# A change to a kernel

A Trainium2 kernel in raw Bass. Each change is traced through the code before it is run; then its result is given, and at the end why.

## The inputs

From the reference program:

~~~python
D_MODEL = 1024
BATCH = 1
SEQ = 512
DEPTH = 1
CHUNK = 64
Q_BLOCK = 128
HEAD_DIM = 64
N_DIFF_HEADS = 4
N_SB_HEADS = 8
DIFF_WIDTH = N_DIFF_HEADS * 2 * HEAD_DIM
SB_WIDTH = N_SB_HEADS * HEAD_DIM
MIX_WIDTH = DIFF_WIDTH + SB_WIDTH
IN_WIDTH = 3 * MIX_WIDTH
D_FF = 4 * D_MODEL
ROPE_THETA = 10000.0
NORM_EPS = 1e-6
N_MOD = 6
DEPTH_2 = 2
N_MIXERS = 2
EXPAND = 2
D_INNER = EXPAND * D_MODEL
CONV_WIDTH = 31
CONV_IN_PROJ = 3 * D_INNER
RET_HEADS = 4
RET_QK_DIM = D_MODEL // RET_HEADS
RET_V_DIM = D_INNER // RET_HEADS
RET_IN_PROJ = 2 * RET_HEADS * RET_QK_DIM + 2 * D_INNER
CHUNK_2 = 128
ROPE_BASE = 10000.0
EPS = 1e-6
N_CONV_LAYERS = (DEPTH_2 + 1) // 2
N_RET_LAYERS = DEPTH_2 // 2
_first_inputs = second_inputs
_narrow_inputs = second_inputs
M_HEADS = 8
M_DQK = 64
M_DV = 128
M_QK = M_HEADS * M_DQK
M_V = M_HEADS * M_DV
M_CONV = 4
S_HEADDIM = 64
S_INNER = D_MODEL
S_HEADS = S_INNER // S_HEADDIM
S_GROUPS = 4
S_STATE = 128
S_CONV = 4
D_FF_3 = 2752
FFN_CONV = 3
def setup_inputs(seed=0):
    out = dict(first_inputs(seed))
    for name, value in second_inputs(seed + 1).items():
        if name != "x":
            out[name + "_2"] = value
    for name, value in third_inputs(seed + 2).items():
        if name != "x":
            out[name + "_3"] = value
    return out
def setup_inputs(seed=0):
    import zlib
    import numpy as np
    out = dict(_drawn_inputs(seed))
    spreads = {}
    factors = {'mix_norm_g': 3.235, 'lambda_q1': 5.858, 'lambda_k2': 8.0, 'diff_subln_g': 4.43}
    for name, (base, spread) in spreads.items():
        noise = np.random.default_rng([zlib.crc32(name.encode()), seed]).standard_normal(out[name].shape)
        drawn = base * np.exp(spread * noise) if base else spread * noise
        out[name] = __import__('jax').numpy.asarray(drawn.astype(out[name].dtype))
    for name, factor in factors.items():
        out[name] = (out[name] * factor).astype(out[name].dtype)
    return out
~~~

## The kernel

This version passes the check below. Parts that the changes do not touch are left out, as marked.

~~~python
import math
from contextlib import ExitStack, contextmanager
import concourse.bass as bass
import numpy as np
from concourse import mybir
F32 = mybir.dt.float32
F32R = mybir.dt.float32r
I32 = mybir.dt.int32
ALU = mybir.AluOpType
ACT = mybir.ActivationFunctionType
AX_X = mybir.AxisListType.X
ds = bass.ds
P = 128
S = 512
NB = S // P
D = 1024
KC = D // P
TW = 256
# ... lines 19 to 26 left out
S_HEADS, S_GROUPS, S_CONV = 16, 4, 4
# ... lines 28 to 30 left out
CONST_SQ = ["ident", "ones", "rot", "diff_mask", "strict", "strict_neg", "neg_upper", "neg_ones", "causal_neg"]
EXP_AND_LOG = "natural_log_exp_and_others"
def constants():
# ... lines 34 to 43 left out
    sq = {
# ... lines 45 to 54 left out
    squares = np.concatenate([sq[n] for n in CONST_SQ], 1)
    inv = (1.0 / (f(10000.0) ** (np.arange(0, 64, 2, dtype=f) / f(64)))).astype(f)
    ang = np.arange(S, dtype=f)[None, :] * np.tile(inv, 4)[:, None]
    rope = np.stack([np.cos(ang.astype(np.float64)), np.sin(ang.astype(np.float64))], 1).astype(f)
# ... lines 59 to 71 left out
    for _ in range(3):
# ... lines 73 to 81 left out
def col(st, name, c, rows=P):
    return st.params[0:rows, st.col0[name] + c:st.col0[name] + c + 1]
FINISHED, CURRENT = [], []
SEMS_OF = {}
# ... lines 86 to 98 left out
        self.ctx, self.programs, self.inner = ctx, {}, []
# ... lines 100 to 110 left out
    ctx = ExitStack()
    met, = sems(nc, ctx, name, "met")
    part = Part(ctx)
# ... lines 114 to 121 left out
    part.follow = follow
    return part
def zeroing(steps, passed=None):
    part = Part(ExitStack())
    done = [s for step in steps if isinstance(step, Part) for s in SEMS_OF.get(id(step.ctx), [])]
    @part.sync
    def _(sp):
        if passed:
            sp.wait_ge(*passed)
        for s in done:
            sp.sem_clear(s)
# ... lines 133 to 137 left out
    for n, part in enumerate(parts):
        before = meeting(nc, f"{name}{n}")
# ... lines 140 to 148 left out
        def _(sp):
            for s in FINISHED:
                sp.sem_clear(s)
        for part in parts:
# ... lines 153 to 156 left out
    for part in parts:
# ... lines 158 to 161 left out
def load_parts(nc, st, t):
    ctx = ExitStack()
# ... lines 164 to 170 left out
    moves, r, st.col0 = [], 0, {}
# ... lines 172 to 174 left out
        st.col0[name] = r
# ... lines 176 to 211 left out
    part, behind_norm, beside_weights, columns, lam_part = (Part(c) for c in (ctx, *(ExitStack() for _ in range(4))))
    part.c_act = c_act
    part.first_turned = turned, 1
    @part.sync
    def _(sp):
        sp.dma_start(xt, t["x"][0].rearrange("(b p) n -> p b n", p=P)).then_inc(x_in, 16)
    @part.scalar
    def _(act):
        act.dma_start(st.small[:, 8:8 + KC], t["c"][0].rearrange("(k p) -> p k", p=P)).then_inc(c_in, 16)
        act.dma_start(st.squares[:, :, :].rearrange("p s n -> p (s n)"), t["squares"]).then_inc(squares_in, 16)
        act.wait_ge(cleared, 1)
        for dst, src in first_moves:
            act.dma_start(dst, src).then_inc(first_rows_in, 16)
        for dst, src in other_moves[:AT_ONCE]:
            act.dma_start(dst, src).then_inc(rows_in, 16)
# ... lines 227 to 233 left out
    def _(act):
        for dst, src in other_moves[AT_ONCE:AT_ONCE + BEHIND_NORM]:
            act.dma_start(dst, src).then_inc(rows_in, 16)
    @beside_weights.sync
    def _(sp):
        sp.wait_ge(cleared, 1)
        for dst, src in other_moves[AT_ONCE + BEHIND_NORM:]:
            sp.dma_start(dst, src).then_inc(rows_in, 16)
# ... lines 242 to 252 left out
    def _(act):
        act.wait_ge(lam_done, 1)
        act.activation(st.small[:, 2:4], st.small[:, 0:2], ACT.Exp).then_inc(lam_done, 1)
    @part.gpsimd
    def _(pool):
        pool.memset(rows.rearrange("p s n -> p (s n)"), 0.0).then_inc(cleared, 1)
    @part.tensor
    def _(pe):
        pe.wait_ge(squares_in, 16)
        pe.wait_ge(x_in, 16)
        for c in range(KC):
            if c >= 4:
                pe.wait_ge(x_out, c - 3)
            for b in range(NB):
                mm = pe.transpose(st.PS[:, c % 4, b * P:(b + 1) * P], xt[:, b, c * P:(c + 1) * P], st.ident)
            mm.then_inc(xt_turned, 1)
        pe.wait_ge(first_rows_in, 16 * len(first_moves))
        pe.transpose(st.PS[:, 7, 0:P], rows[:, 0, :], st.ident).then_inc(turned, 1)
    @part.vector
    def _(dve):
        for e, c in st.eps.items():
            ins = dve.memset(c, e)
        ins.then_inc(params_out, 1)
    @columns.tensor
    def _(pe):
        pe.wait_ge(rows_in, 16 * len(other_moves))
        for s in range(1, 8):
            mm = pe.transpose(st.PS[:, 4 + (s - 1) // 4, (s - 1) % 4 * P:(s - 1) % 4 * P + used[s]],
                              rows[0:used[s], s, :], st.ident[0:used[s], 0:used[s]])
        mm.then_inc(turned, 1)
    @columns.scalar
    def _(act):
        act.wait_ge(turned, 2)
        act.activation(st.params[:, P:5 * P], st.PS[:, 4, :], ACT.Copy)
        act.activation(st.params[:, 5 * P:n_rows], st.PS[:, 5, 0:tail_rows], ACT.Copy).then_inc(params_out, 1)
    @lam_part.vector
# ... lines 289 to 295 stand in the diff
        dve.drain()
        dve.tensor_reduce(st.small[:, 0:1], lam[:, 4, :], AX_X, ALU.add)
        dve.tensor_reduce(st.small[:, 1:2], lam[:, 5, :], AX_X, ALU.add).then_inc(lam_done, 1)
        dve.wait_ge(lam_done, 2)
        dve.tensor_tensor(st.small[:, 4:5], st.small[:, 3:4], st.small[:, 2:3], ALU.subtract)
        dve.drain()
        dve.tensor_scalar(st.neg_lam, st.small[:, 4:5], -LAMBDA_INIT, None, ALU.add)
        dve.tensor_scalar(st.subln, col(st, "diff_subln_g", 0), 1.0 - LAMBDA_INIT, None, ALU.mult)
    part.eps_in = params_out, 1
    return part, behind_norm, beside_weights, columns, lam_part
def modulation_parts(nc, st, t, c_act, first_turned, norm_sum):
    ctx = ExitStack()
# ... lines 308 to 314 left out
    first = 2 * D // TW
    later = 6 * D // TW - first
# ... lines 317 to 320 left out
    odd_sum = st.extra[:, 0, 0:TW]
    w = t["ada_w"][0].rearrange("(k p) n -> p k n", p=P)
    part, rest, later_v = (Part(c) for c in (ctx, ExitStack(), ExitStack()))
    assert later % N == 0
    def load(sp, slot, s, turn, c0):
        sp.wait_ge(free[s], turn + 1)
        sp.sem_inc(asked, 1)
        sp.dma_start(slot, w[:, :, ds(c0, TW)]).then_inc(landed[s], 16)
    @part.sync
    def _(sp):
        for n in range(first):
            load(sp, SLOT(n % N), n % N, n // N, n * TW)
        sp.wait_ge(free[0], rounds + 1)
# ... lines 334 to 340 left out
    def _(pool):
        for s in range(N):
            pool.nop().then_inc(free[s], 1)
# ... lines 344 to 378 left out
    def _(dve):
        dve.wait_ge(c_act, 1)
        for k, n in enumerate(by_dve):
            dve.wait_ge(landed[n % N], 16 * (n // N) + 16)
            accumulate(dve, SLOT(n % N), sums[:, 2 * k, :], sums[:, 2 * k + 1, :])
            dve.drain().then_inc(added, 1)
            dve.sem_inc(free[n % N], 1)
# ... lines 386 to 393 left out
    def _(dve):
        dve.wait_ge(*first_turned)
        dve.tensor_copy(st.params[:, 0:P], st.PS[:, 7, 0:P])
        dve.wait_ge(by_pe, 1)
        dve.drain()
        bias_and_gain(dve, 0, 2 * KC, 0, "mix_norm_g")
    @later_v.vector
    def _(dve):
        dve.drain()
        with dve.Fori(0, later // N) as i:
            for s in range(N):
                dve.wait_ge(landed[s], i * 16 + 16 * (rounds + 1))
                even = later_sums[:, ds(i * N + s, 1), :]
                accumulate(dve, LATER_SLOT(s)[:, :, :], even.rearrange("p a n -> p (a n)"), odd_sum)
                dve.drain().then_inc(free[s], 1)
                dve.tensor_tensor(even.rearrange("p a n -> p (a n)"), even.rearrange("p a n -> p (a n)"), odd_sum, ALU.add)
                dve.drain().then_inc(later_added, 1)
# ... lines 411 to 413 left out
        def _(pe):
            pe.wait_ge(later_added, n1)
            for n in range(n0, n1):
                for b in range(2):
                    mm = pe.matmul(st.PS[:, 6, 2 * (first + n) + b:2 * (first + n) + b + 1],
                                   later_sums[:, n, b * P:(b + 1) * P], st.ones[:, 0:1], start=True, stop=True)
            mm.then_inc(later_summed, 1)
# ... lines 421 to 425 left out
    def _(dve):
        dve.wait_ge(later_summed, len(later_pe))
        bias_and_gain(dve, 2 * KC, 6 * KC, 1, "ffn_norm_g")
    part.second_slot_free = second_slot_free
    first_slot_read = free[0], rounds + 1 + later // N
    return part, rest, load_later, later_v, later_pe, later_end, first_slot_read
def norm_part(nc, st, name, src, width, eps, gain, shift=None, out=None, split=None, centre=False,
              silu=False, times=None, tmp=None, scratch=None, src_ready=None, banks=(4, 5), banks_free=None):
    ctx = ExitStack()
    n = len(src)
    squared, added, rstd_in, scaled = sems(nc, ctx, name, "squared added rstd scaled")
    total, centred = sems(nc, ctx, name, "total centred") if centre else [None, None]
    silued, timed = sems(nc, ctx, name, "silued timed") if silu else [None] * 2
    hi_in, lo_in = sems(nc, ctx, name, "hi lo") if split else [None, None]
    scratch = st.spare[:, 0:6, :] if scratch is None else scratch
    mean, rstd = (scratch[:, k, :] for k in (4, 5))
    NSQ = 4
    TOTAL, SUMSQ = (st.PS[:, k, :] for k in banks)
    sq = scratch[:, 0:NSQ, :]
    y = out or tmp or src
    shift_after = bool(shift and out and not silu)
    part = Part(ctx)
    part.out_ready = lambda c: (scaled, c + 1)
    part.ready = lambda k: (lo_in, k + 1)
    @part.tensor
    def _(pe):
        if banks_free:
            pe.wait_ge(*banks_free())
        if centre:
            for c in range(n):
                pe.wait_ge(*src_ready(c))
                mm = pe.matmul(TOTAL, st.ones, src[c], start=(c == 0), stop=(c == n - 1))
            mm.then_inc(total, 1)
        for c in range(n):
            pe.wait_ge(squared, c + 1)
            pe.matmul(SUMSQ, st.ones, sq[:, c % NSQ, :], start=(c == 0), stop=(c == n - 1)).then_inc(added, 1)
    @part.scalar
    def _(act):
        act.drain()
        for c in range(n):
            if centre:
                act.wait_ge(centred, c + 1)
            elif src_ready:
                act.wait_ge(*src_ready(c))
            if c >= NSQ:
                act.wait_ge(added, c - NSQ + 1)
            act.activation(sq[:, c % NSQ, :], src[c], ACT.Square).then_inc(squared, 1)
# ... lines 473 to 475 left out
        act.activation(rstd, sq[:, 0, :], ACT.Exp, scale=-0.5).then_inc(rstd_in, 1)
        def hi(c):
            if times:
                act.wait_ge(timed, c + 1)
            if shift and not silu and not out:
                act.activation(split[0][c], y[c], ACT.Identity, bias=shift[c]).then_inc(hi_in, 1)
            else:
                act.activation(split[0][c], y[c], ACT.Copy).then_inc(hi_in, 1)
        LAG = 3 if silu else 0
        for c in range(n + LAG):
            if c < n and (silu or split or shift_after):
                act.wait_ge(scaled, c + 1)
# ... lines 488 to 495 left out
    def _(dve):
        dve.drain()
        if centre:
# ... lines 499 to 501 left out
            for c in range(n):
                dve.tensor_tensor(src[c], src[c], mean, ALU.subtract).then_inc(centred, 1)
        dve.wait_ge(rstd_in, 1)
        b_folded = shift and not silu and not out
        def lo(c):
            dve.wait_ge(hi_in, c + 1)
            dve.scalar_tensor_tensor(split[1][c], y[c], shift[c] if b_folded else 0.0,
                                     split[0][c].bitcast(F32), ALU.add, ALU.subtract).then_inc(lo_in, 1)
        MULT, LO = 2, (5 if times else 3)
        dve.drain()
        for c in range(n + LO):
            if c < n:
                dve.scalar_tensor_tensor(y[c], src[c], gain[c], rstd, ALU.mult, ALU.mult).then_inc(scaled, 1)
# ... lines 515 to 520 left out
def first_norm_parts(nc, st, src, eps, gain, shift, hi, lo, tmp, scratch, eps_in):
    ctx = ExitStack()
    squared, added, rstd_in, scaled, hi_in, lo_in = sems(nc, ctx, "n1", "squared added rstd scaled hi lo")
    sums, apply = Part(ctx), Part(ExitStack())
    SUMSQ, rstd = st.PS[:, 5, :], scratch[:, 5, :]
    def norm_sum(pe, c):
        pe.wait_ge(squared, c + 1)
        pe.matmul(SUMSQ, st.ones, scratch[:, c % 4, :], start=(c == 0), stop=(c == KC - 1)).then_inc(added, 1)
    @sums.scalar
    def _(act):
        act.drain()
        for c in range(KC):
            if c >= 4:
                act.wait_ge(added, c - 3)
            act.activation(scratch[:, c % 4, :], src[c], ACT.Square).then_inc(squared, 1)
        act.wait_ge(added, KC)
        act.wait_ge(*eps_in)
        act.activation(scratch[:, 0, :], SUMSQ, ACT.Ln, bias=st.eps_col(eps), scale=1.0 / D)
        act.drain()
        act.activation(rstd, scratch[:, 0, :], ACT.Exp, scale=-0.5).then_inc(rstd_in, 1)
    @apply.scalar
    def _(act):
        for c in range(KC):
            act.wait_ge(scaled, c + 1)
            act.activation(hi[c], tmp[c], ACT.Identity, bias=shift[c]).then_inc(hi_in, 1)
    @apply.vector
    def _(dve):
        def low(c):
            dve.wait_ge(hi_in, c + 1)
            dve.scalar_tensor_tensor(lo[c], tmp[c], shift[c], hi[c].bitcast(F32),
                                     ALU.add, ALU.subtract).then_inc(lo_in, 1)
        dve.wait_ge(rstd_in, 1)
        dve.drain()
        for c in range(KC + 2):
            if c < KC:
                dve.scalar_tensor_tensor(tmp[c], src[c], gain[c], rstd, ALU.mult, ALU.mult).then_inc(scaled, 1)
# ... lines 557 to 559 left out
class EarlyNorm:
    def __init__(self, nc, st, name, src_seg, eps, gain, split, shift=None, inner=None, scratch=19):
        self.nc, self.st, self.src, self.eps, self.gain, self.split = nc, st, src_seg, eps, gain, split
        self.shift, self.inner = shift, inner
        self.ctx = ExitStack()
# ... lines 565 to 571 left out
        A = st.A
# ... lines 573 to 576 left out
        self.sq = [[A[:, scratch + 2 + 2 * k + j, :] for j in range(2)] for k in range(n)]
# ... lines 578 to 582 left out
        src_seg.after = self.after_tile
        self.part = Part(self.ctx)
# ... lines 585 to 594 left out
    def scalar(self, act):
        st, X = self.st, self.st.X
        def squares(c):
            act.wait_ge(*self.src.result_ready(c))
# ... lines 599 to 605 left out
            ins.then_inc(self.squared, 1)
        def raw(c):
            act.activation(self.RH[c], X[:, c, :], ACT.Copy, scale=self.gain[c]).then_inc(self.raw_hi, 1)
# ... lines 609 to 624 left out
        act.activation(self.rstd, self.acc[0], ACT.Exp, scale=-0.5).then_inc(self.rstd_in, 1)
        act.activation(self.wide, self.acc[0], ACT.Exp, scale=-0.5).then_inc(self.rstd_in, 1)
        if self.inner:
            act.activation(self.inner[2], self.acc[1], ACT.Exp, scale=-0.5).then_inc(self.rstd_in, 1)
        for c in range(8):
            act.wait_ge(self.made, c + 1)
            y = st.PS[:, 4 + c % 2, :]
            if self.shift:
                act.activation(self.split[0][c], y, ACT.Identity, bias=self.shift[c]).then_inc(self.hi_in, 1)
            else:
                act.activation(self.split[0][c], y, ACT.Copy).then_inc(self.hi_in, 1)
        for c in range(8 * bool(self.inner)):
            act.activation(X[:, c, :], X[:, c, :], ACT.Copy, scale=self.inner[3][c]).then_inc(self.gained, 1)
    def raw_low(self, dve, c):
        dve.wait_ge(self.raw_hi, c + 1)
        dve.scalar_tensor_tensor(self.RL[c], self.st.X[:, c, :], self.gain[c], self.RH[c].bitcast(F32),
                                 ALU.mult, ALU.subtract).then_inc(self.raw_lo, 1)
    def after_tile(self, dve, i, p):
        for c in (4 * i + 2 * p, 4 * i + 2 * p + 1):
# ... lines 644 to 646 left out
            if c:
                dve.wait_ge(self.squared, c + 1)
# ... lines 649 to 652 left out
    def vector(self, dve):
        st, X = self.st, self.st.X
# ... lines 655 to 665 left out
        dve.wait_ge(self.rstd_in, 1)
        def low(c):
            dve.wait_ge(self.hi_in, c + 1)
# ... lines 669 to 696 left out
        st = self.st
# ... lines 698 to 712 left out
class CentredNorm:
    def __init__(self, nc, st, name, src_seg, eps, gain, bias, split, pre=None):
        self.st, self.src, self.gain, self.bias, self.split, self.pre = st, src_seg, gain, bias, split, pre
        self.eps = eps * pre[1] if pre else eps
        self.ctx = ExitStack()
# ... lines 718 to 724 left out
        self.sq = [spare(3 + k) for k in range(4)]
        self.own = [spare(7), spare(9), spare(8), spare(9), spare(8), spare(9), spare(10), spare(11)]
        self.TOTAL, self.SUMSQ = st.PS[:, 4, :], st.PS[:, 5, :]
        src_seg.after = self.after_tile
        self.part = Part(self.ctx)
# ... lines 730 to 745 left out
    def tensor(self, pe):
# ... lines 747 to 749 left out
        for c in (6, 7):
            pe.wait_ge(*((self.gained, c + 1) if self.pre else self.src.result_ready(c)))
# ... lines 752 to 756 left out
        for c in range(KC):
            pe.wait_ge(self.squared, c + 1)
            pe.matmul(self.SUMSQ, ones, self.sq[c % 4], start=(c == 0 and not self.pre),
                      stop=(c == KC - 1)).then_inc(self.summed, 1)
    def scalar(self, act):
        st, X = self.st, self.st.X
        act.drain()
        for c in range(KC if self.pre else 0):
            act.wait_ge(*self.src.result_ready(c))
# ... lines 766 to 770 left out
        for c in range(KC):
# ... lines 772 to 774 left out
            act.activation(self.sq[c % 4], X[:, c, :], ACT.Square).then_inc(self.squared, 1)
        act.wait_ge(self.summed, KC)
        act.activation(self.sq[0], self.SUMSQ, ACT.Ln, bias=st.eps_col(self.eps), scale=1.0 / D)
        act.drain()
        act.activation(self.rstd, self.sq[0], ACT.Exp, scale=-0.5).then_inc(self.rstd_in, 1)
        for c in range(KC):
            act.wait_ge(self.scaled, c + 1)
            act.activation(self.split[0][c], X[:, c, :], ACT.Identity, bias=self.bias[c]).then_inc(self.hi_in, 1)
# ... lines 783 to 785 left out
    def vector(self, dve):
# ... lines 787 to 790 left out
        for c in range(KC):
            dve.tensor_tensor(X[:, c, :], X[:, c, :], self.mean, ALU.subtract).then_inc(self.centred, 1)
        dve.wait_ge(self.rstd_in, 1)
        dve.drain()
        def low(c):
            dve.wait_ge(self.hi_in, c + 1)
            dve.scalar_tensor_tensor(self.split[1][c], X[:, c, :], self.bias[c], self.split[0][c].bitcast(F32),
                                     ALU.add, ALU.subtract).then_inc(self.lo_in, 1)
        for c in range(KC + 2):
            if c < KC:
                dve.scalar_tensor_tensor(X[:, c, :], X[:, c, :], self.gain[c], self.rstd,
                                         ALU.mult, ALU.mult).then_inc(self.scaled, 1)
# ... lines 803 to 808 left out
def split_part(nc, st, name, src, hi, lo):
    ctx = ExitStack()
    made, hi_in, lo_in = sems(nc, ctx, name, "made hi lo")
    part = Part(ctx)
    part.ready = lambda k: (lo_in, k + 1)
    @part.scalar
    def _(act):
        act.wait_ge(made, 1)
        for c in range(len(src)):
            act.activation(hi[c], src[c], ACT.Copy).then_inc(hi_in, 1)
    @part.vector
    def _(dve):
        dve.drain().then_inc(made, 1)
        for c in range(len(src)):
            dve.wait_ge(hi_in, c + 1)
            dve.tensor_tensor(lo[c], src[c], hi[c].bitcast(F32), ALU.subtract).then_inc(lo_in, 1)
# ... lines 825 to 828 left out
        self.halves = halves
# ... lines 830 to 832 left out
class Seg:
# ... lines 834 to 850 left out
    def result_ready(self, chunk):
# ... lines 852 to 860 left out
def tiles(w, rhs, n, col0, act=None, dve=None, **more):
    order, halves = more.pop("order", None), more.pop("halves", None)
    if n == 1:
        s = Seg(w, rhs, 1, [Phase(col0, act, dve, order)], **more)
    else:
        s = Seg(w, rhs, n // 2, [Phase(col0 + p * TW, act, dve, order, halves=halves) for p in range(2)], **more)
    return s
# ... lines 868 to 885 left out
def weights_part(nc, st, name, steps):
    ctx = ExitStack()
# ... lines 888 to 912 left out
        before = sum((g.base + q) % 2 == slot for q in range(p))
# ... lines 914 to 922 left out
    part = Part(ctx)
    part.inner = [g for g in steps if isinstance(g, Part)]
# ... lines 925 to 942 left out
    def _(dve):
        def seg(g):
# ... lines 945 to 949 left out
            for t, turn, slot, i, p in seg_tiles(dve, g):
# ... lines 951 to 962 left out
                if ph.halves:
                    ins.then_inc(made, 1)
                    hi, lo = (h[:, ds(i * 4 + 2 * p, 2), :] for h in ph.halves)
# ... lines 966 to 1001 left out
    def _(pe):
        pe.nop().then_inc(multiplied, SLOTS)
        def seg(g):
            parts = kparts(g)
            for t, turn, slot, i, p in seg_tiles(pe, g):
# ... lines 1007 to 1010 left out
                hi, lo = g.rhs
# ... lines 1012 to 1077 left out
def to_chunks(st, c0, func=ACT.Copy, scale=1.0, step=4):
    def act(e, acc, i, p):
        return e.activation(st.A[:, ds(i * step + (c0 + 2 * p), 2), :], acc, func, scale=scale)
    return act
def to_tokens(view):
    def act(e, acc, i, p):
        return e.activation(view[:, :, ds(i * (2 * TW) + p * TW, TW)],
# ... lines 1085 to 1094 left out
def add_to_x(st, gate=None, x_scale=1.0):
# ... lines 1096 to 1103 left out
        return ins
    return dve
def chunks(t, a, n):
    return [t[:, a + c, :] for c in range(n)]
def rope_parts(nc, st, t, tables_free, groups=((0, 4, 1), (5, 2, 6), (3, 7))):
    ctx = ExitStack()
# ... lines 1110 to 1116 stand in the diff
    def _(sp):
        sp.wait_ge(*tables_free)
        sp.dma_start(st.spare[:, 0:2, :], t["rope"]).then_inc(tables_in, 16)
    def group(chunks_of):
        part = Part(ExitStack())
# ... lines 1122 to 1129 stand in the diff
            dve.wait_ge(tables_in, 16)
            for c in chunks_of:
                dve.wait_ge(rotated, ORDER.index(c) + 1)
                dve.tensor_tensor(SINED(c), ROTATED(c), sin, ALU.mult).then_inc(by_sin, 1)
                dve.tensor_tensor(st.A[:, c, :], st.A[:, c, :], cos, ALU.mult)
            dve.drain()
            for c in chunks_of:
                dve.tensor_tensor(st.A[:, c, :], st.A[:, c, :], SINED(c), ALU.add).then_inc(done, 1)
            dve.drain()
        return part
    return tables, [group(g) for g in groups], lambda h: (done, max(ORDER.index(h), ORDER.index(4 + h)) + 1)
def attention_part(nc, st, rope_done, hi, lo):
    ctx = ExitStack()
    (scored, maxed, exped, weighted, turned, wt_copied, summed, squared, ss_in, rstd_in, head_out) = sems(
        nc, ctx, "diff", "scored maxed exped weighted turned wt_copied summed squared ss rstd head_out")
    z_in, logged, sp_in, joined, suffixed, a_in, pv_done, pair_out, opened, hi_in, lo_in = sems(
        nc, ctx, "stick", "z logged softplus joined suffixed a pv pair_out opened hi lo")
# ... lines 1147 to 1151 left out
    SQ, LN, RSTD = st.A[:, 30, :], st.spare[:, 0, :], st.A[:, 31, :]
# ... lines 1153 to 1166 left out
    part = Part(ctx)
    part.ready = lambda k: (lo_in, SPLIT.index(k) + 1)
    part.k_order = SPLIT
    part.first_head_done = head_out, 1
    @part.tensor
    def _(pe):
# ... lines 1173 to 1182 left out
        def turn(n):
# ... lines 1184 to 1187 left out
            if qb == 1 and h:
                pe.wait_ge(rstd_in, h)
# ... lines 1190 to 1192 left out
        def weigh(n):
            h, qb = divmod(n, NB)
            pe.wait_ge(wt_copied, n + 1)
            if qb == 0 and h:
                pe.wait_ge(squared, h)
# ... lines 1198 to 1202 left out
        def square_sum(h):
            pe.wait_ge(squared, h + 1)
            pe.wait_ge(wt_copied, min(NB * h + NB + 1, last))
            pe.matmul(TURNED, st.ones, SQ, start=True, stop=True).then_inc(ss_in, 1)
# ... lines 1207 to 1279 left out
    def _(act):
# ... lines 1281 to 1322 left out
        def head_square(h):
# ... lines 1324 to 1326 left out
            act.drain().then_inc(squared, 1)
        def head_rstd(h):
# ... lines 1329 to 1333 left out
            act.activation(RSTD, LN, ACT.Exp, scale=-0.5).then_inc(rstd_in, 1)
        def high(c):
            if c < DH:
                act.wait_ge(head_out, c + 1)
            act.activation(hi[c], RESULT[c], ACT.Copy).then_inc(hi_in, 1)
# ... lines 1339 to 1367 left out
    def _(dve):
# ... lines 1369 to 1407 left out
        def head_norm(h):
            dve.wait_ge(rstd_in, h + 1)
            dve.scalar_tensor_tensor(st.A[:, h, :], st.A[:, h, :], st.subln, RSTD,
                                     ALU.mult, ALU.mult).then_inc(head_out, 1)
        def low(c):
            dve.wait_ge(hi_in, SPLIT.index(c) + 1)
            dve.tensor_tensor(lo[c], RESULT[c], hi[c].bitcast(F32), ALU.subtract).then_inc(lo_in, 1)
# ... lines 1415 to 1434 left out
    def _(pool):
        for h in range(SH - 1):
            pool.wait_ge(sp_in, later_of(h))
            if h:
                pool.wait_ge(suffixed, first_of(h - 1))
            pool.tensor_tensor(JOINED, area(SP, 1, 2), area(SP, 2), ALU.add)
            pool.drain()
            pool.tensor_tensor(JOINED[:, P:2 * P], JOINED[:, P:2 * P], area(SP, 3), ALU.add).then_inc(joined, 1)
    return part
def rotary_parts(nc, st, t, memory_free, chunk_ready):
    ctx = ExitStack()
# ... lines 1446 to 1451 left out
    def _(sp):
        sp.wait_ge(*memory_free)
        sp.dma_start(posi, t["positions_2"].to_broadcast([P, S])).then_inc(pos_in, 16)
    @sines.scalar
    def _(act):
        act.wait_ge(angled, 1)
        act.activation(sin, ang, ACT.Sin)
        act.activation(half_sin, ang, ACT.Sin, scale=0.5).then_inc(sine, 1)
# ... lines 1460 to 1469 left out
        for part in TWO_PI:
# ... lines 1471 to 1493 left out
def retention_part(nc, st, t):
    ctx = ExitStack()
    decay_in, scored, decayed, pv_done, copied, squared, added, ss_in, rstd_in, normed = sems(
# ... lines 1497 to 1499 left out
    SUM = lambda h: st.spare[:, 12 + h % 2, :]
    SQ = lambda h, e: st.spare[:, 14 + (3 * h + e) % 2, :] if e else SUM(h)
    O = lambda h, e: st.A[:, (2 * h, 2 * h + 1, 8 + 2 * h, 9 + 2 * h)[e], :]
    part, release = Part(ctx), Part(ExitStack())
    @part.sync
    def _(sp):
        sp.dma_start(st.spare[:, 0:4, :], t["decay"]).then_inc(decay_in, 16)
# ... lines 1507 to 1590 left out
    def _(pe):
        pe.wait_ge(decayed, NB * RET_HEADS)
        pe.wait_ge(copied, NB * RET_HEADS)
    @release.scalar
    def _(act):
        act.wait_ge(normed, NB * RET_HEADS)
# ... lines 1597 to 1606 left out
    ctx = ExitStack()
# ... lines 1608 to 1610 left out
    part, rest = Part(ctx), Part(ExitStack())
# ... lines 1612 to 1630 left out
    def _(dve):
        dve.drain()
        dve.memset(st.Bh[:, 0:2, :].bitcast(F32), 0.0)
        dve.memset(heads_with_one(st)[:, :, :, P], 1.0)
        dve.drain()
        dve.tensor_copy(st.Bh[hs, 0, :], negM)
        dve.drain()
        dve.tensor_tensor(st.Bh[hs, 1, :], negM, st.Bh[hs, 0, :].bitcast(F32), ALU.subtract)
        dve.wait_ge(turned, 1)
        dve.tensor_copy(st.cols[:, 0:16 * NB].rearrange("p (b n h) -> p n b h", b=NB, n=2),
                        st.PS[:, 6, 0:2 * NB * M_HEADS].rearrange("p (n b h) -> p n b h", n=2, b=NB))
    @part.scalar
    def _(act):
        act.preload_act_table_set(EXP_AND_LOG)
        act.wait_ge(biased, 1)
        act.activation(t1, g_f, ACT.Abs)
        act.drain()
        act.activation(t1, t1, ACT.Exp, scale=-1.0)
        act.drain()
        act.activation(t1, t1, ACT.Ln, bias=1.0).then_inc(logged, 1)
        act.wait_ge(m_ready, 1)
        act.activation(floor, t2, ACT.Exp, scale=-1.0).then_inc(floor_in, 1)
    @rest.tensor
    def _(pe):
        pe.wait_ge(scanned, 1)
        pe.wait_ge(floor_in, 1)
        for n, rows in enumerate((g_i, floor)):
            for b in range(NB):
                at = (n * NB + b) * M_HEADS
                mm = pe.transpose(st.PS[:, 6, at:at + M_HEADS], rows[:, b * P:(b + 1) * P], st.ident[hs, hs])
        mm.then_inc(turned, 1)
    return part, rest
def mlstm_part(nc, st):
    ctx = ExitStack()
    (scored, spread, exped, weighted, pv_done, kept, squared, measured, rstd_in, scaled, turned, head_out) = sems(
        nc, ctx, "ml", "scored spread exped weighted pv kept squared measured rstd scaled turned head_out")
# ... lines 1667 to 1670 left out
    SQ = lambda h, q: st.A[:, 25 + 2 * (h % 2), q * P:(q + 1) * P]
    table = lambda k: st.A[:, 26, 32 * k:32 * k + 32]
    SS, T, LN, R, FLOOR = (table(k) for k in range(5))
# ... lines 1674 to 1678 left out
    part = Part(ctx)
# ... lines 1680 to 1725 left out
    def _(act):
        def squares(h):
            act.wait_ge(kept, h + 1)
            if h >= 2:
                act.wait_ge(squared, h - 1)
# ... lines 1731 to 1733 left out
            ins.then_inc(squared, 1)
        def rstd(g):
# ... lines 1736 to 1738 left out
            act.activation(group(R, g), group(LN, g), ACT.Exp, scale=-0.5).then_inc(rstd_in, 1)
# ... lines 1740 to 1762 left out
    def _(dve):
# ... lines 1764 to 1769 left out
        def measure(g):
            dve.wait_ge(squared, GROUP * (g + 1))
# ... lines 1772 to 1777 left out
        def scale(h):
            dve.wait_ge(rstd_in, h // GROUP + 1)
# ... lines 1780 to 1782 left out
            ins.then_inc(scaled, 1)
# ... lines 1784 to 1817 left out
    ctx = ExitStack()
# ... lines 1819 to 1822 left out
    part, rest = Part(ctx), Part(ExitStack())
# ... lines 1824 to 1851 left out
    def _(dve):
        dve.wait_ge(turned, 1)
        dve.tensor_scalar(st.cols[:, 0:64], st.PS[:, 6, 0:64], -1.0, None, ALU.mult)
        dve.tensor_copy(st.cols[:, 64:128], st.PS[:, 6, 64:128])
        dve.tensor_copy(st.spare[:, 9, 64:192], st.PS[:, 6, 128:256])
        dve.drain().then_inc(cols_in, 1)
# ... lines 1858 to 1874 left out
    def _(pe):
        pe.wait_ge(dt_in, 1)
        pe.wait_ge(summed, 1)
        pe.wait_ge(decayed, 1)
        for n, rows in enumerate((total, dt, grown, left)):
            for b in range(NB):
                mm = pe.transpose(st.PS[:, 6, 64 * n + 16 * b:64 * n + 16 * b + 16], rows[:, b * P:(b + 1) * P],
                                  st.ident[hs, hs])
        mm.then_inc(turned, 1)
    return part, rest
def mamba_inputs_part(nc, st, name, first, x_ready, banks_free):
    ctx = ExitStack()
    turned, scaled = sems(nc, ctx, name, "turned scaled")
    XT = st.A[:, 0:8, :].rearrange("p (b c) n -> p b (c n)", b=NB)
    dt = st.cols[:, 64:128].rearrange("p (b h) -> p b h", b=NB)
    part = Part(ctx)
    part.done = (scaled, 4)
    @part.tensor
    def _(pe):
        pe.wait_ge(*banks_free)
        for c in range(first, first + 4):
            pe.wait_ge(*x_ready(c))
            for b in range(NB):
                mm = pe.transpose(st.PS[:, 4 + c % 4, b * P:(b + 1) * P], st.A[:, 16 + c, b * P:(b + 1) * P], st.ident)
            mm.then_inc(turned, 1)
    @part.vector
    def _(dve):
        for c in range(first, first + 4):
            dve.wait_ge(turned, c - first + 1)
            dve.tensor_tensor(XT[:, :, c * P:(c + 1) * P].rearrange("p b (r n) -> p b r n", r=2),
                              st.PS[:, 4 + c % 4, :].rearrange("p (b r n) -> p b r n", b=NB, r=2),
                              dt[:, :, 2 * c:2 * c + 2].unsqueeze(3).to_broadcast([P, NB, 2, 64]),
                              ALU.mult).then_inc(scaled, 1)
    return part
def mamba_parts(nc, st, b_ready, x_done):
    ctx = ExitStack()
# ... lines 1911 to 1929 left out
    turn, front, part = Part(ExitStack()), Part(ExitStack()), Part(ctx)
# ... lines 1931 to 1942 left out
    def _(pe):
        pe.wait_ge(*x_done)
        for g in range(S_GROUPS):
            pe.wait_ge(*b_ready(g))
        for b in range(NC):
            for g in range(S_GROUPS):
                mm = pe.transpose(st.PS[:, 4 + b, g * P:(g + 1) * P], st.A[:, 24 + g, b * P:(b + 1) * P], st.ident)
            mm.then_inc(bt_in, 1)
        pe.matmul(st.PS[:, 7, 0:64], st.ident[:, P - 1:P].to_broadcast([P, P]), st.spare[:, 9, 64:128],
                  start=True, stop=True).then_inc(end_in, 1)
    @turn.scalar
    def _(act):
        for b in range(NC):
            act.wait_ge(bt_in, b + 1)
            act.activation(BT[b], st.PS[:, 4 + b, :], ACT.Copy).then_inc(bt_kept, 1)
        act.wait_ge(end_in, 1)
        act.activation(st.spare[:, 9, 192:256], st.PS[:, 7, 0:64], ACT.Copy).then_inc(dec_in, 1)
    @front.gpsimd
    def _(pool):
        pool.wait_ge(*x_done)
        for b in range(NC):
            if b == 2:
                pool.wait_ge(s_in, 1)
            pool.tensor_tensor(heads_of(XD[b]), heads_of(XT[:, b, :]),
                               left[:, b, :].unsqueeze(2).to_broadcast([P, S_HEADS, 64]), ALU.mult).then_inc(xd_in, 1)
    @front.tensor
    def _(pe):
        state(pe, 0)
# ... lines 1971 to 2048 left out
    def _(dve):
# ... lines 2050 to 2093 left out
        for c in range(2, 8):
            weight(2 * c)
            weight(2 * c + 1)
            join(c - 1)
            skip(c - 2)
        join(7)
# ... lines 2100 to 2128 stand in the diff
            act.activation(hi[c], src[c], ACT.Copy).then_inc(hi_in, 1)
# ... lines 2130 to 2143 stand in the diff
    Y = st.A[:, 0:8, :].rearrange("p (b c) n -> p b (c n)", b=NB)
    part = Part(ctx)
    @part.tensor
    def _(pe):
        for b in range(NB):
            for c in range(KC):
                mm = pe.transpose(st.PS[:, 2 * b + c // 4, (c % 4) * P:(c % 4 + 1) * P],
                                  st.X[:, c, b * P:(b + 1) * P], st.ident)
            mm.then_inc(turned, 1)
    @part.scalar
    def _(act):
        for b in range(0, NB, 2):
            act.wait_ge(turned, b + 1)
            act.activation(Y[:, b, :].rearrange("p (c n) -> p c n", c=2), st.PS[:, 2 * b:2 * b + 2, :],
                           ACT.Copy).then_inc(copied, 1)
    @part.vector
    def _(dve):
        for b in range(1, NB, 2):
            dve.wait_ge(turned, b + 1)
            dve.tensor_copy(Y[:, b, :].rearrange("p (c n) -> p c n", c=2), st.PS[:, 2 * b:2 * b + 2, :]).then_inc(copied, 1)
    @part.sync
    def _(sp):
        for pair in range(2):
            sp.wait_ge(copied, 2 * pair + 2) if pair else sp.wait_ge(copied, NB)
            sp.dma_start(out[0].rearrange("(b p) n -> p b n", p=P)[:, 2 * pair:2 * pair + 2, :],
                         Y[:, 2 * pair:2 * pair + 2, :]).then_inc(stored, 16)
        sp.wait_ge(stored, 32)
# ... lines 2171 to 2183 left out
def param(st, name, c, m=P):
    return st.params[0:m, ds(c + st.col0[name], 1)]
def conv_tiles(st, w, rhs, n, col0, dst, name, bias, taps, first=0):
# ... lines 2187 to 2194 left out
    return tiles(w, rhs, n, col0, act=act, dve=dve, order="dve+act")
def conv_module_steps(nc, st, w, rhs, rescale):
    ctx = ExitStack()
# ... lines 2198 to 2332 left out
        steps.append(tiles(wd, B, 4, 0, row0=g * D, rows=rows, ready=made,
                           dve=add_to_x(st, x_scale=ALPHA if g == 0 else 1.0)))
    return steps
def program(nc, t, out, stop=None):
    ctx = ExitStack()
    st = Store()
# ... lines 2339 to 2342 left out
    with ctx:
        base = -(-nc.sbuf_base // 32) * 32
        st.Bh, st.Bl = sb("Bh", [P, KC, S], F32R), sb("Bl", [P, KC, S], F32R)
        st.spare = nc.alloc_sbuf_tensor_at("spare", [P, 2 * KC, S], F32, offset=base)
        assert nc.sbuf_base >= base + 2 * KC * S * 4
        st.X = sb("X", [P, KC, S])
        early = -(-nc.sbuf_base // 32) * 32
        st.A = sb("A", [P, 32, S])
        st.early = nc.alloc_sbuf_tensor_at("early", [P, 2 * KC, S], F32R, offset=early)
        assert nc.sbuf_base == early + 32 * S * 4
        st.raw = sb("raw", [P, 8, S])
        st.Wh, st.Wl = sb("Wh", [P, SLOTS, KC, TW], F32R), sb("Wl", [P, SLOTS, KC, TW], F32R)
        st.Hh, st.Hl = sb("Hh", [P, KC, S], F32R), sb("Hl", [P, KC, S], F32R)
        st.params = sb("params", [P, 8 * P])
        st.squares = sb("squares", [P, len(CONST_SQ), P])
        st.round_sq = sb("round_sq", [P, 3, P], F32R)
        st.ident_r, st.causal_neg_r, st.strict_neg_r = (st.round_sq[:, k, :] for k in range(3))
        st.small = sb("small", [P, 16])
        st.cols = sb("cols", [P, 128])
        mod = sb("mod", [P, 64])
        st.heads = sb("heads", [16, 8])
        st.skip = sb("skip", [P, 8])
        st.inv_freq = sb("inv_freq", [P, 1])
        misc = sb("misc", [P, 8])
        st.extra = sb("extra", [P, 2, S])
        st.vec = sb("vec", [P, KC, 2], F32R)
        st.vec_sum = sb("vec_sum", [P, 8])
        st.gain_3_4 = sb("gain_3_4", [P, 2 * KC])
        st.PS = ctx.enter_context(nc.psum_tensor("PS", [P, 8, S], F32))
        st.mod, st.gain = mod[:, 0:48], mod[:, 48:64]
        st.neg_lam, st.subln = misc[:, 0:1], misc[:, 1:2]
        st.eps = {1e-6: misc[:, 2:3], 1e-5: misc[:, 3:4], 1e-5 * 1e-6: misc[:, 4:5]}
        st.eps_col = lambda e: st.eps[e]
        st.sq = {n: st.squares[:, k, :] for k, n in enumerate(CONST_SQ)}
        st.ident, st.ones = st.sq["ident"], st.sq["ones"]
        st.raw_slot = lambda s: st.raw[:, 4 * s:4 * s + 4, :].rearrange("p c (h n) -> p (c h) n", h=2)
        st.stage = st.A[:, 28:32, :].rearrange("p (s b) n -> p s b n", s=2)
        A = lambda a, n: chunks(st.A, a, n)
        X = chunks(st.X, 0, KC)
        H, B = (st.Hh, st.Hl), (st.Bh, st.Bl)
        halves = lambda pair: (chunks(pair[0], 0, KC), chunks(pair[1], 0, KC))
        both = (chunks(st.Hh, 0, 8) + chunks(st.Bh, 0, 8), chunks(st.Hl, 0, 8) + chunks(st.Bl, 0, 8))
        pcols = lambda name, n, first=0: [col(st, name, first + c) for c in range(n)]
        mcols = lambda k: [st.mod[:, 8 * k + c:8 * k + c + 1] for c in range(KC)]
        gcols = lambda k: [st.gain[:, 8 * k + c:8 * k + c + 1] for c in range(KC)]
        tokens = lambda a, n: st.A[:, a:a + n, :].rearrange("p (b c) n -> p b (c n)", b=NB)
        def first_steps():
            load, behind_norm, beside_weights, columns, lam_part = load_parts(nc, st, t)
            norm_sums, norm1, norm_sum, norm1_ready = first_norm_parts(
                nc, st, X, 1e-6, gcols(0), mcols(0), *halves(H), A(0, 8), st.A[:, 16:22, :], load.eps_in)
            mod_products, mod_rest, load_later, mod_later, mod_sums, mod_end, slot_read = modulation_parts(
# ... lines 2394 to 2396 left out
            dq = tiles(w_in, H, 2, 0, act=to_chunks(st, 0), ready=norm1_ready)
            dk = tiles(w_in, H, 2, 512, act=to_chunks(st, 4))
            dv = tiles(w_in, H, 2, 1024, mode="tokens", act=to_tokens(tokens(8, 4)))
            sq = tiles(w_in, H, 2, 1536, act=to_chunks(st, 12, scale=0.125))
            sk = tiles(w_in, H, 2, 2048, act=to_chunks(st, 16))
            sv = [tiles(w_in, H, 1, 2560 + n * TW, mode="tokens", act=to_tokens(v[:, :, n * TW:(n + 1) * TW]))
                  for n in range(2)]
            beside = ((), (0, 1, 2, 3), (), (), (4,), (5, 6), (7,), (8, 9), (10,), (11, 12), (13,), (14, 15))
            for seg, at in ((dq, 0), (dk, 2), (dv, 4), (sq, 6), (sk, 8), (sv[0], 10), (sv[1], 11)):
                seg.beside_load = lambda sp, i, p, at=at: [load_later(sp, n) for n in beside[at + p]]
            dq.beside_load = lambda sp, i, p: mod_products.second_slot_free(sp) if p == 0 else [load_later(sp, n) for n in beside[1]]
# ... lines 2408 to 2415 stand in the diff
            def _(dve):
                vector_halves(st, dve, st.mod[:, 24:32])
                a, b = (st.col0[name] for name in ("final_norm_g", "conv_norm_2"))
                dve.tensor_tensor(st.gain_3_4[:, 0:KC], st.params[:, a:a + KC], st.params[:, b:b + KC], ALU.mult)
                dve.tensor_scalar(st.gain_3_4[:, KC:2 * KC], st.params[:, a:a + KC], D ** -0.5, None, ALU.mult)
            return part
        def squared_relu(e, s, acc, i, p):
            return e.scalar_tensor_tensor(s, acc, 0.0, s, ALU.max, ALU.mult)
        def second_steps(attention, done):
            w_out = tiles(t["w_out"][0], H, 4, 0, dve=add_to_x(st, st.mod[:, 16:24]), ready=attention.ready)
            w_out.k_order = attention.k_order
            norm2 = EarlyNorm(nc, st, "n2", w_out, 1e-6, gcols(1), halves(H), shift=mcols(3))
            ffn = []
            for q in range(FF1 // D):
                up = tiles(t["w_ff1"][0], H, 4, q * D, act=staged_copy(st, ACT.Relu),
                           dve=on_stage(st, squared_relu), halves=B, ready=None if q else norm2.ready)
                if q == 0:
                    up.early = norm2
                ffn += [up, tiles(t["w_ff2"][0], B, 4, 0, row0=q * D, dve=add_to_x(st, st.mod[:, 40:48]),
                                  ready=up.result_ready)]
            rstd3 = st.A[:, 28, :]
            norm4 = EarlyNorm(nc, st, "n4", ffn[-1], 1e-6, [st.gain_3_4[:, c:c + 1] for c in range(KC)], halves(H),
                              inner=([st.gain_3_4[:, KC + c:KC + c + 1] for c in range(KC)], 1e-6, rstd3,
                                     pcols("final_norm_g", 8)))
            def rescale(pool):
                pool.wait_ge(norm4.rstd_in, 3)
# ... lines 2442 to 2469 left out
        w3 = t["w_in_3"][0]
# ... lines 2471 to 2476 left out
        at_gb = at_ga + D
# ... lines 2478 to 2481 left out
        def third_steps():
# ... lines 2483 to 2487 left out
            def to_parts(e, acc, i, p):
# ... lines 2489 to 2491 left out
                hi = st.Bh[:, ds(i * 4 + 2 * p, 2), :]
# ... lines 2493 to 2515 left out
        def fourth_steps():
# ... lines 2517 to 2521 left out
            o = tiles(w3, H, 4, at_o, act=staged_copy(st, ACT.Sigmoid), dve=on_stage(st, times_h), halves=B)
            dt_rows = tiles(w3, H, 1, at_dt, width=S_HEADS, act=rows_to(0, S_HEADS), order="gate")
            steps, steps_rest = steps_parts(nc, st, dt_rows.all_staged)
            values = conv_tiles(st, w3, H, 4, at_xbc, 16, "sc", "s_conv_b_3", S_CONV)
            keys, queries = ([conv_tiles(st, w3, H, 1, at_xbc + D + (2 * k + n) * TW, 24 + 4 * k + 2 * n, "sc",
# ... lines 2527 to 2529 left out
            inputs = first_inputs, mamba_inputs_part(nc, st, "mx1", 4, values.act_ready, first_inputs.done)
            turn, front, mamba = mamba_parts(nc, st, lambda g: keys[g // 2].act_ready(0), inputs[1].done)
            return [
                *apart(nc, "mem", mlstm_part(nc, st)),
                o,
                tiles(w3, H, 4, at_ga, act=to_chunks(st, 0, ACT.Sigmoid)),
                tiles(t["p_a_3"][0], B, 4, 0, dve=gated, ready=o.result_ready),
# ... lines 2537 to 2540 left out
        def fifth_steps():
            def times_y(e, acc, i, p):
                y = st.A[:, ds(i * 4 + (16 + 2 * p), 2), :]
                return e.tensor_tensor(y, y, st.stage[:, p, :, :], ALU.mult)
            def merge(e, s, acc, i, p):
                e.tensor_tensor(s, acc, st.A[:, ds(i * 4 + 2 * p, 2), :], ALU.mult)
# ... lines 2547 to 2553 stand in the diff
            ffn = gated_ffn_steps(nc, st, t, H, B, ln1.ready)
# ... lines 2555 to 2561 stand in the diff
        attention = steps[-1]
        more = second_steps(attention, [*start, *steps[:-1]])
        steps += more[:-1] + [zeroing([attention, *more[:-3]])] + more[-1:] + third_steps()
        stage(nc, *start, weights_part(nc, st, "w1", steps))
        if stop != "w1":
            stage(nc, weights_part(nc, st, "w2", fourth_steps() + fifth_steps()))
def kernel(**inputs):
# ... lines 2569 to 2580 left out
~~~

## The check

Each version is built for the chip and then run in the instruction-level simulator with its race detector on. The run must end, and the outputs must be finite and agree with the reference within bounds. A version can fail by a data race, a semaphore race, a deadlock, NaN or inf, wrong values, a read of memory that it has not written, or a refusal by the build. The simulator fills memory that was never written with NaN and refuses most reads of bytes that still belong to an earlier tile. The race detector takes semaphore waits and drains, with what follows from them, as order. Queue order serves between TensorE's matmuls and transposes, except in the row-tile case below; on another engine it does not order a compute instruction's write after an earlier compute instruction's read, whatever the distance. It also counts as data races, when nothing orders them, two engines on one PSUM bank and 32-partition quadrant, reads included; two matmuls from different row tiles of one tiling mode into one bank and quadrant; and two Pool instructions in which different Q7 cores both read or both write the same 16 partitions, the cores being counted from each operand's start partition. A wait on an engine's compute instruction covers its earlier compute instructions. Most reads of SBUF or PSUM bytes last written under another tensor's name are refused, padding included.

## Change 1, to the kernel above

~~~diff
--- before.py
+++ after.py
@@ -289,7 +289,6 @@
     def _(dve):
         for k, name in enumerate(("ident", "causal_neg", "strict_neg")):
             dve.tensor_copy(st.round_sq[:, k, :], st.sq[name])
-        dve.wait_ge(params_out, 2)
         dve.wait_ge(const_in, 16 * n_const)
         dve.tensor_tensor(lam[:, 4, :], lam[:, 0, :], lam[:, 1, :], ALU.mult)
         dve.tensor_tensor(lam[:, 5, :], lam[:, 2, :], lam[:, 3, :], ALU.mult)
@@ -1110,7 +1109,8 @@
     tables_in, rotated, by_sin, done = sems(nc, ctx, "rope", "tables_in rotated by_sin done")
     cos, sin = st.spare[:, 0, :], st.spare[:, 1, :]
     ORDER = [c for g in groups for c in g]
-    ROTATED = lambda c: st.PS[:, (4, 5, 7)[ORDER.index(c) % 3], :]
+    BANK = (4, 5, 7, 4, 5, 7, 5, 7)
+    ROTATED = lambda c: st.PS[:, BANK[ORDER.index(c)], :]
     SINED = lambda c: st.spare[:, 2 + ORDER.index(c) % 3, :]
     tables = Part(ctx)
     @tables.sync
@@ -1122,8 +1122,9 @@
         @part.tensor
         def _(pe):
             for c in chunks_of:
-                if ORDER.index(c) >= 3:
-                    pe.wait_ge(by_sin, ORDER.index(c) - 2)
+                n = ORDER.index(c)
+                if BANK[n] in BANK[:n]:
+                    pe.wait_ge(by_sin, max(k for k in range(n) if BANK[k] == BANK[n]) + 1)
                 pe.matmul(ROTATED(c), st.sq["rot"], st.A[:, c, :], start=True, stop=True).then_inc(rotated, 1)
         @part.vector
         def _(dve):
@@ -2100,29 +2101,30 @@
         skip(6)
         skip(7)
     return turn, front, part
-def group_norm_part(nc, st, src, gain, hi, lo, src_ready):
+def group_norm_parts(nc, st, src, gain, hi, lo, src_ready):
     ctx = ExitStack()
     squared, ss_in, rstd_in, scaled, hi_in, done = sems(nc, ctx, "gn", "squared ss rstd scaled hi done")
     SQ = lambda c: st.spare[:, 8 + c, :]
-    part = Part(ctx)
+    squares, part = Part(ctx), Part(ExitStack())
     part.ready = lambda k: (done, k + 1)
+    @squares.scalar
+    def _(act):
+        for c in range(8):
+            act.wait_ge(*src_ready(c))
+            act.activation(SQ(c), src[c], ACT.Square).then_inc(squared, 1)
     @part.tensor
     def _(pe):
+        pe.wait_ge(squared, 8)
         for g in range(S_GROUPS):
-            pe.wait_ge(squared, 2 * g + 2)
             pe.matmul(st.PS[:, 4 + g, :], st.ones, SQ(2 * g), start=True, stop=False)
             pe.matmul(st.PS[:, 4 + g, :], st.ones, SQ(2 * g + 1), start=False, stop=True).then_inc(ss_in, 1)
     @part.scalar
     def _(act):
-        for c in range(8):
-            act.wait_ge(*src_ready(c))
-            act.activation(SQ(c), src[c], ACT.Square).then_inc(squared, 1)
         act.preload_act_table_set(EXP_AND_LOG)
         for g in range(S_GROUPS):
             act.wait_ge(ss_in, g + 1)
             act.activation(SQ(2 * g), st.PS[:, 4 + g, :], ACT.Ln, bias=st.eps_col(1e-6), scale=1.0 / (2 * P))
-        act.drain()
-        for g in range(S_GROUPS):
+            act.drain()
             act.activation(SQ(2 * g), SQ(2 * g), ACT.Exp, scale=-0.5).then_inc(rstd_in, 1)
         for c in range(8):
             act.wait_ge(scaled, c + 1)
@@ -2130,14 +2132,15 @@
     @part.vector
     def _(dve):
         dve.drain()
-        for c in range(8):
-            dve.wait_ge(rstd_in, c // 2 + 1)
-            dve.scalar_tensor_tensor(src[c], src[c], gain[c], SQ(c // 2 * 2), ALU.mult, ALU.mult).then_inc(scaled, 1)
-        dve.drain()
-        for c in range(8):
-            dve.wait_ge(hi_in, c + 1)
-            dve.tensor_tensor(lo[c], src[c], hi[c].bitcast(F32), ALU.subtract).then_inc(done, 1)
-    return part
+        for c in range(8 + 3):
+            if c < 8:
+                dve.wait_ge(rstd_in, c // 2 + 1)
+                dve.scalar_tensor_tensor(src[c], src[c], gain[c], SQ(c // 2 * 2),
+                                         ALU.mult, ALU.mult).then_inc(scaled, 1)
+            if c >= 3:
+                dve.wait_ge(hi_in, min(c - 1, 8))
+                dve.tensor_tensor(lo[c - 3], src[c - 3], hi[c - 3].bitcast(F32), ALU.subtract).then_inc(done, 1)
+    return squares, part
 def store_part(nc, st, out):
     ctx = ExitStack()
     turned, copied, stored = sems(nc, ctx, "out", "turned copied stored")
@@ -2408,8 +2411,8 @@
             rope_tables, rope, rope_done = rope_parts(nc, st, t, slot_read)
             attention = attention_part(nc, st, rope_done, *halves(H))
             return (load, norm_sums, behind_norm, mod_products, mod_rest), [
-                norm1, mod_later, dq, beside_weights, columns, dk, dv, mod_sums[0], sq, mod_sums[1], sk, mod_sums[2], sv[0], rope[0],
-                mod_sums[3], sv[1], rope_tables, rope[1], mod_sums[4], rope[2], lam_part, mod_end, attention]
+                norm1, lam_part, mod_later, dq, beside_weights, columns, dk, dv, mod_sums[0], sq, mod_sums[1], sk, mod_sums[2], sv[0], rope[0],
+                mod_sums[3], sv[1], rope_tables, rope[1], mod_sums[4], rope[2], mod_end, attention]
         def shift_columns():
             part = Part(ExitStack())
             @part.vector
@@ -2547,7 +2550,8 @@
                 e.drain()
                 return e.tensor_tensor(s, s, st.A[:, ds(i * 4 + (8 + 2 * p), 2), :], ALU.add)
             z = tiles(w3, H, 4, at_z, act=staged_copy(st, ACT.Silu), dve=times_y)
-            y_norm = group_norm_part(nc, st, A(16, 8), pcols("s_norm_g_3", 8), *halves(B), src_ready=z.result_ready)
+            gb = [tiles(w3, H, 2, at_gb + 2 * n * TW, act=to_chunks(st, 4 * n, ACT.Sigmoid)) for n in range(2)]
+            y_squares, y_norm = group_norm_parts(nc, st, A(16, 8), pcols("s_norm_g_3", 8), *halves(B), src_ready=z.result_ready)
             p_b = tiles(t["p_b_3"][0], B, 4, 0, dve=on_stage(st, merge), halves=H, ready=y_norm.ready)
             w_out = tiles(t["w_out_3"][0], H, 4, 0, dve=add_to_x(st, x_scale=ALPHA), ready=p_b.result_ready)
             ln1 = CentredNorm(nc, st, "l1", w_out, 1e-5, pcols("ln1_g_3", 8), pcols("ln1_b_3", 8), halves(H))
@@ -2555,7 +2559,7 @@
             ln2 = norm_part(nc, st, "l2", X, D, 1e-5, pcols("ln2_g_3", 8), pcols("ln2_b_3", 8),
                             out=X, centre=True, src_ready=ffn[-1].result_ready)
             return [
-                z, tiles(w3, H, 4, at_gb, act=to_chunks(st, 0, ACT.Sigmoid)), y_norm,
+                z, y_squares, gb[0], y_norm, gb[1],
                 p_b, w_out, ln1.part, *ffn, ln2,
                 meeting(nc, "last"), store_part(nc, st, out)]
         start, steps = first_steps()
~~~

### Trace

1. The diff, in order:
   - `lam_part.vector` loses `dve.wait_ge(params_out, 2)`.
   - RoPE: PSUM banks come from `BANK = (4,5,7,4,5,7,5,7)`, and PE waits on `by_sin` according to bank reuse.
   - Group norm: split into `squares` and `part`. PE waits `squared, 8` once, Ln/drain/Exp run per group, and the scale and low-half loops are merged with a lag of 3.
   - `lam_part` moves from behind `rope[2]` to behind `norm1`.
   - `gb` becomes two segments of two tiles (A chunks 0-3 and 4-7). The order is `z, y_squares, gb[0], y_norm, gb[1], p_b`.

2. Does the moved `lam_part` deadlock? The second `params_out` increment comes from `columns.scalar`, which now stands behind `lam_part.scalar` on ACT. That ACT part waits `lam_done, 1`, which comes from DVE. The old wait at the new place would therefore have closed a cycle, but it is gone. DVE now waits only for `const_in` and then for `lam_done` 2. ACT waits `lam_done` 1, does Exp and raises it to 2. The two increments are strictly ordered. The `const_in` DMAs are in left-out lines. DMAs in the start parts would be ahead. In `beside_weights` they would follow the dq loads and their slot waits, and the printed `mod_products` `free` increments precede `lam_part`. No printed line forms a cycle.

3. Are the operands of the moved part written?
   - `round_sq` copies read `squares`, loaded by DMA with `squares_in`. PE waits `squares_in, 16` before the transpose that raises `turned`. DVE in the modulation rest waits `*first_turned`, ahead of `lam_part`. That chain is closed.
   - Columns 0:4 of `small` do not meet the c columns at 8:16.
   - The reduces follow `dve.drain()`. The `small[:,4:5]` write and read have a drain between them.

4. `st.subln` reads `col(st, "diff_subln_g", 0)`. Is that column written by then? Columns 0..127 are written by the DVE line `dve.tensor_copy(st.params[:, 0:P], st.PS[:, 7, 0:P])`, followed by `dve.drain()`, ahead of `lam_part`. Columns from 128 on come from `columns.scalar`, which is now later. The order of names that sets `col0` is left out. `mix_norm_g` must be in the first block, since `bias_and_gain` uses it before `columns`. The ada bias (48 columns) plus two norm gains (8 each) leave room for one subln column. The printed lines neither prove nor refute its place, so this is a residual risk.

5. Do others lose the order that `params_out, 2` gave DVE? Later DVE work waits on later ACT instructions. In attention `low` waits `hi_in`, and ACT's `high` stands behind `columns.scalar`. A wait on an ACT compute instruction covers its earlier compute instructions. `shift_columns` comes after those waits.

6. RoPE by hand, ORDER 0,4,1,5,2,6,3,7.
   - n=0,1,2 take banks 4,5,7 with no wait.
   - n=3 (bank 4) waits 1, n=4 (bank 5) waits 2, n=5 (bank 7) waits 3.
   - n=6 (bank 5) has last user k=4 and waits 5. n=7 (bank 7) has last user k=5 and waits 6.
   - `by_sin` counts tensor_tensors in ORDER, so each value covers the read of that bank. Both awaited values belong to the previous group, so there is no cycle.
   - SINED for n=6 is spare 2, last read in group 1 (n=3), and a `dve.drain()` ends each group.

   Might attention's first PE writes meet the DVE reads of banks 5 and 7? Its bank map is left out. The last read of bank 4 is now n=3 rather than n=6. Bank 7 work would need DVE/ACT results behind `rope[2]` on DVE. The printed lines show no conflict.

7. Group norm squares: `SQ(c)` is spare 8+c, which aliases Bl chunk c. ACT waits `z.result_ready(c)`, a DVE result of z, behind DVE's mamba work and behind PE's z matmuls. gb[0] has rhs H, so nothing touches Bl in between. PE waits `squared` 8, and ACT squares stand before gb[0] on ACT, so there is no cycle. Banks 4..7 take one group each, as before.

8. ACT, per group: Ln into SQ(2g) after `ss_in` g+1, which covers both PE reads. Then drain, then Exp in place. The drain separates the write from its read.

9. The merged DVE loop: low half c-3 overwrites SQ(c-3). Is an earlier read of that buffer still open? DVE queue order does not close a write after a read.
   - Trip c=3: wait `hi_in` 2. ACT's second hi waited `scaled` 2, so the scales of chunks 0 and 1, the readers of SQ(0), are complete. lo[0] is safe.
   - c=4: `hi_in` 3, and lo[1] writes SQ(1), read only by PE for group 0, closed through `ss_in` and `rstd_in`.
   - c=5: `hi_in` 4, `scaled` 4, so readers 2 and 3 of SQ(2) are done. lo[2] is safe.
   - c=7: `hi_in` 6 covers chunks 4 and 5, and lo[4] writes SQ(4).
   - c=9: min(8,8)=8, so readers 6 and 7 are done and lo[6] is safe.
   - c=10: `hi_in` 8, lo[7].

   The wait is one more than the data needs, and that one closes the even chunks. Progress: at c=3 four scales are issued while two hi's are needed; at c=9 all eight are issued. There is no hang. `hi` goes to Bh, disjoint from SQ.

10. gb split: n=2 gives one iteration with p=0,1. Columns start at `at_gb` and `at_gb`+512, and the chunks are 0,2 and 4,6, two each. That covers the old eight chunks once.

11. `merge` on DVE reads A 0:8, written by ACT. Chunks 0-3 (gb[0]) precede Exp on ACT and are covered by `rstd_in`. Chunks 4-7 (gb[1]) now come after y_norm on ACT, so does any wait still cover them? p_b has i=0 on tiles 0,1 and i=1 on tiles 2,3. Only i=1 reads 4-7. The accumulators that gb[1] used must be evacuated by ACT before PE reuses them, and DVE waits on PE. With two or fewer tiles in flight this reaches gb[1]'s last ACT write before tile 2. The accumulator waits are in left-out lines, but banks 4..7 are held by the norm, leaving banks 0..3: two tiles of two banks.

12. p_b writes H while gb[1] reads H as rhs. The first H write follows p_b matmuls. The Trainium skill's tensor-engine page states that MATMULs complete in program order, so gb[1]'s reads are finished. `p_b.ready` is the low-half semaphore, still in SPLIT-free order k+1.

13. Weighing: the riskiest visible new access is lo[c-3] over the rstd in SQ, closed by `dve.wait_ge(hi_in, min(c - 1, 8))`. The `diff_subln_g` column and attention's first banks depend on unprinted lines. If the column lay beyond 127, a race or unwritten read would come first. The forecast is that the version passes.

Verdict before the run: it passes the check (chance of passing: 80 in 100).

### Result

The version passed the check. It also gave the right result on a Trainium2 chip.

## Why change 1 passed

A near version failed with a data race:

~~~text
RaceCondition: Single-core race (core 0)
WRITE(Bl) without proper synchronization with prior op READ(spare_49) which is DVE instruction #1615, but this WRITE is only synchronized with DVE instructions through #1614.
[cut]
~~~

From that version to this one:

~~~diff
--- before.py
+++ after.py
@@ -2139,5 +2139,5 @@
                                          ALU.mult, ALU.mult).then_inc(scaled, 1)
             if c >= 3:
-                dve.wait_ge(hi_in, c - 2)
+                dve.wait_ge(hi_in, min(c - 1, 8))
                 dve.tensor_tensor(lo[c - 3], src[c - 3], hi[c - 3].bitcast(F32), ALU.subtract).then_inc(done, 1)
     return squares, part
~~~

The easiest place to break is the merged DVE loop. `SQ = lambda c: st.spare[:, 8 + c, :]` lies on the bytes of Bl chunk c. `lo[c - 3]` therefore overwrites `SQ(c - 3)`. For an even chunk e that buffer holds the rstd which `SQ(c // 2 * 2)` gives to two scales, chunks e and e+1. The old code finished every scale, then a `dve.drain()`, before any low half. The new loop has no drain there, and the check states that queue order does not order a write after an earlier read on DVE.

`dve.wait_ge(hi_in, min(c - 1, 8))` supplies the order. At c=3 it asks for 2. ACT's second `hi` waits for `scaled` 2, so both readers of `SQ(0)` have finished. At c=5, 7 and 9 it asks for 4, 6 and 8, which does the same for chunks 2, 4 and 6.

The near version waited `c - 2`, which is 1 at c=3. That covers the scale of chunk 0 only. The message says this: the WRITE(Bl) is synchronized through #1614, and READ(spare_49) is #1615. The pair is likely `lo[0]` against the scale of chunk 1, since the message does not name the chunk. Odd chunks hold no rstd, so their low halves meet no such reader.

The trace in hindsight. Step 9 decided it: it ran the even chunks and found the wait that covers both readers of each rstd. One phrase there is false. "The wait is one more than the data needs" fails at c=10, where `lo[7]` needs `hi_in` 8 and `min(9, 8)` is 8; it holds for c=3 to 9. The conclusion stands, because chunk 7 is odd.

Steps 2, 4, 6 and 11 rested in part on left-out lines: where the `const_in` loads stand, the column of `diff_subln_g`, attention's banks, and the accumulator waits. The pass settles these doubts for the checker. The chip run gave the right result but proves no ordering.

To carry over. When a drain between two DVE loops is replaced by a lagged merge, list every reader of the bytes each write overwrites through an alias, and check that the awaited count covers the last reader, not just the producer of the operand.
